# A change to a kernel

A Trainium2 kernel in raw Bass. Each change is traced through the code before it is run; then its result is given, and at the end why.

## The inputs

From the reference program:

~~~python
D_MODEL = 1024
BATCH = 1
SEQ = 1024
DEPTH = 1
DEC_BATCH = 8
DEC_SEQ = 1
PAST_LEN = 8192
PAGE_SIZE = 128
MIX_WIDTH = D_MODEL
HGRN_WIDTH = MIX_WIDTH // 2
HGRN_HEADS = 4
HGRN_DK = HGRN_WIDTH // HGRN_HEADS
HGRN_DV = HGRN_WIDTH // HGRN_HEADS
HGRN_CHUNK = 64
POOL_WIDTH = MIX_WIDTH - HGRN_WIDTH
POOL_WINDOWS = (2, 4, 8, 16)
POOL_GROUPS = len(POOL_WINDOWS)
POOL_GROUP_DIM = POOL_WIDTH // POOL_GROUPS
POOL_STATE = max(POOL_WINDOWS) - 1
IN_PROJ = 4 * HGRN_WIDTH + POOL_WIDTH
MEM_LEN = 256
X_HEADS = 4
X_HEAD_DIM = D_MODEL // X_HEADS
D_FF = -(-8 * D_MODEL // (3 * 256)) * 256
EPS = 1e-6
kernel_name = "hgrn2_pool_hybrid_decode_step"
_drawn_inputs = setup_inputs
def setup_inputs(seed: int = 0) -> dict:
    key = jax.random.key(seed)
    ks = jax.random.split(key, 24)
    f32 = jnp.float32
    nrm = lambda k, s, sc: jax.random.normal(k, s, f32) * sc
    gain = lambda k, s: 1.0 + 0.02 * jax.random.normal(k, s, f32)
    return {
        "x_prompt": nrm(ks[0], (BATCH, SEQ, D_MODEL), 1.0),
        "x_sample": nrm(ks[1], (DEC_BATCH, DEC_SEQ, D_MODEL), 1.0),
        "mem_prompt": nrm(ks[2], (BATCH, MEM_LEN, D_MODEL), 1.0),
        "state_hgrn": nrm(ks[3], (DEPTH, DEC_BATCH, HGRN_HEADS, HGRN_DK, HGRN_DV), 0.3),
        "state_pool": nrm(ks[4], (DEPTH, DEC_BATCH, POOL_STATE, POOL_WIDTH), 1.0),
        "cache_mem_k": nrm(ks[5], (DEPTH, DEC_BATCH, MEM_LEN, X_HEADS, X_HEAD_DIM), 1.0),
        "cache_mem_v": nrm(ks[6], (DEPTH, DEC_BATCH, MEM_LEN, X_HEADS, X_HEAD_DIM), 1.0),
        "g_mix": gain(ks[7], (DEPTH, D_MODEL)),
        "w_in": nrm(ks[8], (DEPTH, D_MODEL, IN_PROJ), D_MODEL ** -0.5),
        "hgrn_lb": nrm(ks[9], (DEPTH + 1, HGRN_WIDTH), 0.1),
        "hgrn_norm": gain(ks[10], (DEPTH, HGRN_WIDTH)),
        "pool_mix": nrm(ks[11], (DEPTH, POOL_GROUPS, POOL_GROUP_DIM, POOL_GROUP_DIM), POOL_GROUP_DIM ** -0.5),
        "pool_scale": gain(ks[12], (DEPTH, POOL_WIDTH)),
        "w_out": nrm(ks[13], (DEPTH, MIX_WIDTH, D_MODEL), MIX_WIDTH ** -0.5),
        "g_mem": gain(ks[14], (DEPTH, D_MODEL)),
        "w_mem_kv": nrm(ks[15], (DEPTH, D_MODEL, 2 * D_MODEL), D_MODEL ** -0.5),
        "g_cross": gain(ks[16], (DEPTH, D_MODEL)),
        "w_cq": nrm(ks[17], (DEPTH, D_MODEL, D_MODEL), D_MODEL ** -0.5),
        "w_co": nrm(ks[18], (DEPTH, D_MODEL, D_MODEL), D_MODEL ** -0.5),
        "g_ffn": gain(ks[19], (DEPTH, D_MODEL)),
        "w_ffn_in": nrm(ks[20], (DEPTH, D_MODEL, 2 * D_FF), D_MODEL ** -0.5),
        "w_ffn_out": nrm(ks[21], (DEPTH, D_FF, D_MODEL), D_FF ** -0.5),
        "g_final": gain(ks[22], (D_MODEL,)),
    }
def setup_inputs(seed=0):
    import zlib
    import numpy as np
    out = dict(_drawn_inputs(seed))
    spreads = {}
    factors = {'hgrn_norm': 8.0,
     'pool_scale': 5.286,
     'g_mem': 2.876,
     'g_cross': 8.0,
     'g_ffn': 4.561,
     'g_final': 2.816}
    for name, (base, spread) in spreads.items():
        noise = np.random.default_rng([zlib.crc32(name.encode()), seed]).standard_normal(out[name].shape)
        drawn = base * np.exp(spread * noise) if base else spread * noise
        out[name] = __import__('jax').numpy.asarray(drawn.astype(out[name].dtype))
    for name, factor in factors.items():
        out[name] = (out[name] * factor).astype(out[name].dtype)
    return out
~~~

## The kernel

This version passes the check below. Parts that the changes do not touch are left out, as marked.

~~~python
from contextlib import ExitStack
import numpy as np
import concourse.bass as bass
from concourse import mybir
from concourse.alu_op_type import AluOpType as ALU
ACT = mybir.ActivationFunctionType
F32 = mybir.dt.float32
F32R = mybir.dt.float32r
I32 = mybir.dt.int32
AX_X = mybir.AxisListType.X
P = 128
D = 1024
KB = D // P
TP = 1024
NS = 8
T = TP + NS
CH = 344
NC = T // CH
H = 4
W = 512
# ... lines 21 to 24 left out
PAST = 15
M = 256
XD = 256
# ... lines 28 to 49 left out
    n, done, scaled = 0, 4, 0
    for p in ph:
        p.first, p.done, p.scaled = n, done, scaled
# ... lines 53 to 56 left out
def hybrid_layer(nc, t):
# ... lines 58 to 60 left out
    after = {a.name: b for a, b in zip(phases, phases[1:])}
    after["in0"] = None
    TAIL = ph[f"in{FB - 1}"]
    with ExitStack() as ctx:
        def sem(name):
            return ctx.enter_context(nc.semaphore(name))
        base = 16512
        spot = [base]
        def put(name, shape, dt=F32, at=None):
            free = int(np.prod(shape[1:])) * 4
            off = spot[0] if at is None else at
            if at is None:
                spot[0] += (free + 31) // 32 * 32
            assert off + free <= 229344, (name, off + free)
            return nc.alloc_sbuf_tensor_at(name, list(shape), dt, offset=off)
# ... lines 76 to 82 left out
        ident = put("ident", [P, P])
# ... lines 84 to 89 left out
        gmem = put("gmem", [P, KB])
# ... lines 91 to 99 left out
        comb = put("comb", [P, 32])
# ... lines 101 to 104 left out
        Z = T * 4
# ... lines 106 to 122 left out
        pa = put("pa", [P, TP], at=r0 + 14 * Z)
        pb = put("pb", [P, TP], at=r0 + 15 * Z)
        utok = put("utok", [32, W], at=r0 + 13 * Z)
# ... lines 126 to 130 left out
        r2 = r0 + 16 * Z
        sqacc = put("sqacc", [P, T], at=r2)
        xnew = put("xnew", [P, 2, CH], at=r2 + Z)
        xsq = put("xsq", [P, 2, CH], at=r2 + Z + 2 * CH * 4)
        qT = put("qT", [P, KB, T], at=r0)
        o_lo = put("o_lo", [P, KB, T], F32R, at=r0)
        o_hi = put("o_hi", [P, KB, T], F32R, at=r0 + 8 * Z)
        g2 = r0 + 8 * Z
# ... lines 139 to 147 stand in the diff
        qs = put("qs", [P, KB, P], at=r2 + 24576)
        pr = put("pr", [P, H, XD], at=r2 + 24576 + 4096)
        prT = put("prT", [P, KB, P], at=r2 + 24576 + 8192)
        smax = put("smax", [P, H], at=r2 + 24576 + 13312)
        nmax = put("nmax", [P, H], at=r2 + 24576 + 13312 + 32)
        den = put("den", [P, H], at=r2 + 24576 + 13312 + 64)
        rden = put("rden", [P, H], at=r2 + 24576 + 13312 + 96)
        kc = [put(f"kc{n}", [P, D], at=g2 + 24576 + n * 4096) for n in range(2)]
        v_at = (r2 + 38400, r2 + 8192)
        vc = [[put(f"vc{g}{s}", [P, D], at=v_at[g] + s * 4096) for s in range(2)] for g in range(2)]
        raw_b = put("raw_b", [P, 2, KB, P], at=r2 + 16384)
        raw_v = put("raw_v", [P, 2, KB, P], at=r2 + 8192)
        keys = [vc[0], kc]
        ssc = put("ssc", [P, 2, NS * H], at=r2 + 38016)
        sst = put("sst", [32, 8], at=r2 + 38272)
# ... lines 163 to 169 stand in the diff
        s_lo = put("s_lo", [P, KB, T], F32R, at=r0)
        s_hi = put("s_hi", [P, KB, T], F32R, at=r0 + 8 * Z)
        acc = put("acc", [P, KB, T], at=r2)
# ... lines 173 to 179 left out
        xsq2 = put("xsq2", [P, 2, CH], at=r2 + Z)
        raw7 = [put("raw_c", [P, 2, KB, P], at=g2), raw]
        wh7 = [w_hi[n // 2][:, KP * (n % 2):KP * (n % 2 + 1), :] for n in range(4)]
        wl7 = [w_lo[n // 2][:, KP * (n % 2):KP * (n % 2 + 1), :] for n in range(4)]
        for n in range(3):
            wh7.append(put(f"wh7_{n}", [P, KP, P], F32R, at=g2 + 8192 + n * 4096)[:, :, :])
# ... lines 186 to 208 left out
        pm = ctx.enter_context(nc.psum_tensor("pm", [P, 8, 512], F32))
        bank = [pm[:, b, :] for b in range(8)]
        def wide(b0, n=2):
            return pm[:, b0:b0 + n, :].rearrange("p b c -> p (b c)")
# ... lines 213 to 218 left out
        evac = sem("evac")
# ... lines 220 to 234 left out
        rb_made = sem("rb_made")
# ... lines 236 to 248 left out
        turned = sem("turned")
# ... lines 250 to 285 left out
        sq_made = sem("sq_made")
        sq_added = sem("sq_added")
# ... lines 288 to 294 stand in the diff
        kv_turned = sem("kv_turned")
        kv_nat = sem("kv_nat")
        kn_out = sem("kn_out")
# ... lines 298 to 333 left out
        so_out = sem("so_out")
# ... lines 335 to 432 left out
        def _(sp):
            def load_stripe(p, i, s, wait=True):
# ... lines 435 to 441 left out
                src = v[:, :, bass.ds(i * step + (off + extra), P)]
                if p.name == "kv":
                    dst, arrived, _ = raw_slot(p, i, s)
                    sp.dma_start(dst, src).then_inc(arrived, 16)
                else:
                    sp.dma_start(raw[:, s, 0:kb, :], src).then_inc(raw_in[s], 16)
# ... lines 448 to 454 left out
            for n in range(9):
                t0, rows = y_block(n)
# ... lines 457 to 460 left out
            sp.dma_start(xt[8][own:rows, :], t["x_sample"].rearrange("b o d -> (b o) d")).then_inc(xt_in[2], 16)
# ... lines 462 to 534 left out
            for p in phases:
# ... lines 536 to 558 left out
                if p.name == "gu":
                    for n in range(p.stripes):
# ... lines 561 to 566 left out
                        if n == 6:
                            sp.wait_ge(utok_made, 4)
                            sp.dma_start(t["pool_prompt"][0], utok[0:PAST, :]).then_inc(stored, 16)
                            sp.dma_start(t["pool_sample"][:, PAST - 1, :], utok[PAST:PAST + NS, :]).then_inc(stored, 16)
                            sp.dma_start(t["pool_sample"][:, 0:PAST - 1, :], t["state_pool"][:, 1:PAST, :]).then_inc(stored, 16)
# ... lines 572 to 576 left out
                    sp.wait_ge(S0_made, PAIRS + 1)
                    sp.dma_start(t["hgrn_prompt"][0].rearrange("h k v -> k h v"), hg["S0"][:, :, :]).then_inc(stored, 16)
                if p.name == "cq":
# ... lines 580 to 585 stand in the diff
                        sp.wait_ge(ssc_made, 2 * b + s - 2)
                    sp.dma_start(keys[b % 2][s][:, :],
                                 k_rows[b * M + s * P:b * M + (s + 1) * P, :]).then_inc(kc_in[b % 2][s], 16)
                def load_values(n, s):
                    v_rows = t["cache_mem_v"].rearrange("b m h d -> (b m) (h d)")
# ... lines 591 to 597 stand in the diff
                                 v_rows[n * M + s * P:n * M + (s + 1) * P, :]).then_inc(vc_in[n % 2][s], 16)
                if p.name == "cq":
                    for s in range(2):
# ... lines 601 to 605 left out
                if p.name == "kv":
                    sp.wait_ge(mem_step, 6)
# ... lines 608 to 631 left out
                elif p.name != "kv":
                    with sp.Fori(at, p.stripes // 2) as i:
# ... lines 634 to 646 stand in the diff
                            load_values(n, s)
            for n, (c, k1) in enumerate(Y_SENT):
                k0 = Y_SENT[n - 1][1] + 1 if n and Y_SENT[n - 1][0] == c else 0
                part_of_y = (slice(None), slice(k0, k1 + 1), slice(c * CH, (c + 1) * CH))
                sp.wait_ge(y_made, n + 1)
                sp.dma_start(t["y_cols"][part_of_y], acc[part_of_y]).then_inc(y_out[c], 16)
# ... lines 653 to 655 left out
            sp.wait_ge(kn_out, 16)
# ... lines 657 to 672 left out
        def _(pool):
            pool.memset(ident[:, :], 0.0).then_inc(setup, 1)
# ... lines 675 to 690 left out
            pool.tensor_tensor(sel[:, :], ident[0:64, 0:NS], ident[0:64, 32:32 + NS], ALU.add).then_inc(sel_made, 1)
# ... lines 692 to 702 left out
            def v_copy(i, s):
                p_ = 2 * i + s
                pool.wait_ge(evac, ph["gu"].done)
                pool.wait_ge(turned, p_ + 1)
# ... lines 707 to 713 left out
            def sample_v():
                pool.memset(vdup[:, :, :], 0.0).then_inc(vd_made, 1)
                pool.memset(qz[:, :, :, :], 0.0).then_inc(qz_made, 1)
                pool.wait_ge(evac, ph["qfi"].done + 8 * NC)
                pool.wait_ge(vd_made, 1)
                pool.tensor_copy(vdup[:, :, 0:NS], i_[:, :, TP:T])
                pool.tensor_copy(vdup[:, :, 32:32 + NS], i_[:, :, TP:T]).then_inc(vd_made, 1)
            steps = [0]
            def pooling(g):
# ... lines 723 to 731 left out
                pool.wait_ge(evac, ph["gu"].done + NC * (g + 1))
# ... lines 733 to 758 left out
            def final_squares():
                pool.wait_ge(fprod, 3 * NC)
                pool.memset(sqfin[:, :], 0.0).then_inc(fsq_added, 1)
                def one(i, s, c, e, slot):
                    a = acc[:, bass.ds(2 * i + s, 1), c * CH:(c + 1) * CH].squeeze(1)
                    pool.wait_ge(evac, p.done + e + 1)
# ... lines 765 to 787 left out
            def sample_values():
                pool.wait_ge(evac, p.done)
# ... lines 790 to 852 left out
            for p in phases:
                if p.name == "out":
                    mixer_end()
                if p.name in ("out", "co"):
                    pool.wait_ge(evac, p.done + 1)
# ... lines 858 to 906 left out
        def _(act):
            def split_hi(p, i, s, free):
                src, arrived, count = raw_slot(p, i, s) if p.name == "kv" else raw_slot(p, 0, s)
# ... lines 910 to 914 left out
                act.activation(w_hi[s][:, :, :], src, ACT.Copy).then_inc(hi_made, 1)
# ... lines 916 to 926 left out
            def x_square(n):
                rows = y_block(n)[1]
# ... lines 929 to 931 left out
                act.activation(junk[0:rows, :], xt[n][0:rows, :], ACT.Square, accum_out=ss[0:rows, n:n + 1]).then_inc(x_sq, 1)
            def x_round(n):
                c, (k0, k1) = n // 3, PARTS[n % 3]
                act.wait_ge(x_in[n], 16)
                act.activation(x_hi[:, k0:k1, c * CH:(c + 1) * CH], xc[:, c, k0:k1, :], ACT.Copy).then_inc(x_rounded, 1)
            def x_factors(c):
                act.wait_ge(x_sq, 4 * c + 3)
                r_ = rtok[:, 3 * c:3 * c + 3]
                act.activation(r_, ss[:, 3 * c:3 * c + 3], ACT.Ln, scale=1.0 / D, bias=eps[:, 0:1]).then_inc(x_sq, 1)
# ... lines 941 to 963 left out
            def silu(h):
                act.wait_ge(evac, p.done + NC * (8 + h + 1))
                act.activation(q_[:, h, :], q_[:, h, :], ACT.Silu).then_inc(q_act, 1)
            for m in range(2, p.stripes):
# ... lines 968 to 971 left out
                if m == 5:
                    act.wait_ge(evac, p.done + 12)
# ... lines 974 to 976 left out
                    for h in range(H):
                        act.activation(f_[:, h, :], f_[:, h, :], ACT.Copy, scale=omlb[:, h:h + 1]).then_inc(k_act, 1)
# ... lines 979 to 981 left out
            def gates(i, s):
# ... lines 983 to 987 left out
                act.wait_ge(turned, n + 1)
# ... lines 989 to 998 left out
            def kv_read(i, s):
                n = 2 * i + s
                act.wait_ge(turned, n + 2)
                act.wait_ge(o_done, n + 2)
                act.activation(hg["kt"][:, :, :], bank[3].rearrange("p (h c) -> p h c", h=H), ACT.Copy)
                act.activation(hg["vt"][:, :, :], bank[4].rearrange("p (h c) -> p h c", h=H),
                               ACT.Copy).then_inc(kv_out, 1)
# ... lines 1006 to 1023 left out
            def u_rows(g):
# ... lines 1025 to 1028 left out
                act.activation(utok[0:23, g * P:(g + 1) * P], bank[4][0:23, 0:P], ACT.Copy).then_inc(utok_made, 1)
# ... lines 1030 to 1040 left out
            act.wait_ge(evac, p.done + 7 * NC)
            act.activation(g_[:, 0:3, :], g_[:, 0:3, :], ACT.Sigmoid).then_inc(g_act, 1)
            act.wait_ge(evac, p.done + 7 * NC + 2)
            act.activation(g_[:, 3, 0:2 * CH], g_[:, 3, 0:2 * CH], ACT.Sigmoid).then_inc(g_act, 1)
            def mixer_end():
                def round_a(c):
                    for h in range(H):
                        act.wait_ge(*((og_made, h + 1) if c == 0 else (og2_made, H * (c - 1) + h + 1)))
                        act.activation(y_hi[:, h, cols(c)], q_[:, h, cols(c)],
                                       ACT.Copy).then_inc(yhi_made if c == 0 else yhi2_made, 1)
# ... lines 1051 to 1057 left out
                act.wait_ge(evac, ph["gu"].done + 8 * NC)
# ... lines 1059 to 1067 left out
            def norm_factors(n):
# ... lines 1069 to 1071 left out
                act.wait_ge(evac, ph["cq"].done if n == 1 else ph["in0"].done)
                act.activation(r3_, pm[:, 3:6, 0:CH], ACT.Ln, scale=1.0 / D, bias=eps[:, 0:1]).then_inc(rb_made, 1)
                act.wait_ge(rb_made, 2 * n)
                act.activation(r3_, r3_, ACT.Exp, scale=-0.5).then_inc(rb_made, 1)
# ... lines 1076 to 1082 left out
            def memory_in():
                for n in range(2):
                    act.wait_ge(mem_in, 32)
# ... lines 1086 to 1090 left out
                act.activation(rtok[:, 9:11], ss[:, 9:11], ACT.Ln, scale=1.0 / D, bias=eps[:, 0:1]).then_inc(mem_sq, 1)
                act.wait_ge(mem_sq, 3)
                act.activation(rtok[:, 9:11], rtok[:, 9:11], ACT.Exp, scale=-0.5).then_inc(mem_sq, 1)
            def q_block(n):
                if not first(n):
                    act.wait_ge(sc_done, n)
                act.wait_ge(evac, ph["kv"].done)
                act.activation(qs[:, :, :], qT[:, :, n * P:(n + 1) * P], ACT.Copy).then_inc(qs_made, 1)
            def exps(n):
# ... lines 1100 to 1102 left out
                for h in range(H):
                    last = act.activation(pr[:, h, :], wide(0)[:, h * XD:(h + 1) * XD], ACT.Exp, scale=SCALE,
                                          bias=nmax[:, h:h + 1], accum_out=den[:, h:h + 1])
                last.then_inc(ex_made, 1)
            def keys_values(p):
                act.wait_ge(qd_zero, 1)
                act.wait_ge(evac, ph["kv"].done)
                act.activation(qdup[:, :, 0:NS], qT[:, :, TP:T], ACT.Copy)
                act.activation(qdup[:, :, 32:32 + NS], qT[:, :, TP:T], ACT.Copy).then_inc(qd_made, 1)
                for i in range(p.stripes // 2):
                    split_next(p, i, 0, False)
# ... lines 1114 to 1121 stand in the diff
                        q_block(1)
                        act.wait_ge(sq_w, NS)
                        exps(0)
                    if i < 7:
# ... lines 1126 to 1135 stand in the diff
                    act.activation(prT[:, :, :], wide(2).rearrange("p (k c) -> p k c", k=KB), ACT.Copy).then_inc(pt_out, 1)
                    if n + 1 < PAIRS:
                        exps(n + 1)
# ... lines 1139 to 1143 left out
            def silu_chunk(p, i, c, row):
                act.wait_ge(evac, p.done + 6 * i + c + 1)
                cc = row[:, c * CH:(c + 1) * CH]
                act.activation(cc, cc, ACT.Silu).then_inc(silu_made, 1)
            def token_hi(k):
                act.wait_ge(t_dve, OLD + 4 * (k // 4) + 4)
                act.wait_ge(mm_done, ph["in0"].done)
                act.activation(th[:, k, :], xf[:, k, :], ACT.Copy).then_inc(th_made, 1)
            def weight_hi(i, par, n):
# ... lines 1153 to 1160 left out
                act.activation(wh7[n], weight_part(i, par, n), ACT.Copy).then_inc(wh7_made, 1)
# ... lines 1162 to 1181 left out
            def seven(i, par):
                if late(i, par, 1):
                    weight_hi(i, par, 6)
                for c in range(2):
# ... lines 1186 to 1188 left out
                    act.activation(part[c], bank[c][:, 0:Q], ACT.Copy).then_inc(part_made, 1)
# ... lines 1190 to 1198 left out
            def group_hi(f):
                hi, _, row = group_of(f)
                act.wait_ge(sg_in[f % 8], SG_OLD[f % 8] + 16 * (f // 8 + 1))
                act.activation(hi, row, ACT.Copy).then_inc(sg_hi, 1)
# ... lines 1203 to 1209 left out
            def sample_softmax():
                act.wait_ge(ssm, 2)
                act.activation(sp_[:, :, :], bank[7][0:32, 0:M].rearrange("p (a c) -> p a c", a=2), ACT.Exp, scale=SCALE,
                               bias=sst[:, 1:2], accum_out=sst[:, 2:3]).then_inc(sex, 1)
            for p in phases[2:]:
# ... lines 1215 to 1218 left out
                    split_only(p, lambda: (norm_factors(1), memory_in()))
                elif p.name == "kv":
# ... lines 1221 to 1227 stand in the diff
                    in_head(p)
                    sevens(act, seven)
# ... lines 1230 to 1240 left out
            for third in range(NC):
                if third == 2:
                    at = phases[-1].done + 6 * LAST
                    act.wait_ge(fsq_added, 6 * LAST + 5)
                    for s in range(2):
                        act.wait_ge(evac, at + 5 + s)
# ... lines 1247 to 1249 left out
                act.activation(r_, bank[3 + third][:, 0:CH], ACT.Ln, scale=1.0 / D, bias=eps[:, 0:1]).then_inc(yfac, 1)
# ... lines 1251 to 1253 left out
        def _(dve):
            dve.memset(ss[:, :], 1.0).then_inc(chain, 1)
            dve.memset(fac[:, 1:16], 0.0).then_inc(evac, 4)
# ... lines 1257 to 1275 left out
            def spread_factors(c):
                dve.wait_ge(x_wide, c + 1)
                dve.tensor_copy(rb[:, c * CH:(c + 1) * CH], bank[6 + c % 2][:, 0:CH]).then_inc(rb_made if c == 2 else rb_part, 1)
            def first_evac(q):
                s, c = FIRST_CHUNKS[q]
                dve.wait_ge(*((rb_part, c + 1) if c < 2 else (rb_made, 1)))
                dve.wait_ge(mm_done, phases[0].done + q + 1)
                dve.tensor_tensor(proj[:, 4 + s, c * CH:(c + 1) * CH], bank[q][:, 0:CH], rb[:, c * CH:(c + 1) * CH],
                                  ALU.mult).then_inc(evac, 1)
# ... lines 1285 to 1313 left out
            def plain_evac(p, i, s, c, dst):
                dve.wait_ge(mm_done, p.done + 6 * i + 3 * s + c + 1)
                dve.tensor_tensor(dst, bank[c][:, 0:CH], rb[:, c * CH:(c + 1) * CH], ALU.mult).then_inc(evac, 1)
# ... lines 1317 to 1322 left out
            def past_sums():
                dve.wait_ge(past_turned, 1)
                for g in range(H):
                    rows = bank[4][:, g * 120:(g + 1) * 120].rearrange("p (b r) -> p b r", b=NS)
# ... lines 1327 to 1336 left out
            for m in range(2, p.stripes):
                for c in range(NC):
# ... lines 1339 to 1345 left out
                    if (m, c) == (6, 2):
                        dve.wait_ge(k_act, 1 + H)
                        dve.tensor_scalar(fs[:, :, :], f_[:, :, TP:T], -1.0, 1.0, ALU.mult, ALU.add).then_inc(fs_made, 1)
# ... lines 1349 to 1358 left out
            def decays(i, s):
# ... lines 1360 to 1365 left out
                dve.tensor_tensor(flat(hg["lf"]).rearrange("p (n c) -> p n c", c=C),
                                  b4[:, :, C - 1:C].to_broadcast([P, 8, C]), b4, ALU.subtract).then_inc(e_made, 1)
                dve.tensor_tensor(flat(hg["d"]).rearrange("p (n c) -> p n c", c=C), b4,
                                  b4[:, :, MID:MID + 1].to_broadcast([P, 8, C]), ALU.subtract).then_inc(d_made, 1)
# ... lines 1370 to 1407 left out
            dve.tensor_copy(diagonal, q_[:, :, TP:T]).then_inc(qz_made, 1)
# ... lines 1409 to 1498 left out
            def residual(p):
                at = 0 if p.name == "out" else 8 * NC
                def body(i, last):
                    for s in range(2):
                        for c in range(NC):
# ... lines 1504 to 1510 left out
                            dve.tensor_tensor(xn, bank[c][:, 0:CH], xh.bitcast(F32), ALU.add).then_inc(evac, 1)
                            dve.wait_ge(evac, p.done + e + 1)
# ... lines 1513 to 1529 left out
            def queries(p):
                split_lo((p, 0, 1))
                dve.wait_ge(rb_made, 3)
                def body(i, last):
# ... lines 1534 to 1538 left out
                                if n and not (first(i) and s == 0):
                                    split_lo(n)
                    if first(i):
# ... lines 1542 to 1560 stand in the diff
                dve.tensor_copy(rbm[:, :], bank[7][:, 0:M]).then_inc(rbm_made, 1)
                dve.wait_ge(rbm_made, 1)
            def sample_scores(i, s):
# ... lines 1564 to 1566 left out
                for h in range(H):
                    kk = keys[i % 2][s][:, h * XD:(h + 1) * XD]
                    last = dve.tensor_tensor_reduce(kk, kk, wide((2, 6)[i % 2])[:, h * XD:(h + 1) * XD], 1.0, 0.0,
                                                    ALU.mult, ALU.add, ssc[:, s, i * H + h:i * H + h + 1])
                last.then_inc(ssc_made, 1)
            def maxima(n):
                dve.wait_ge(sc_done, n + 1)
                dve.tensor_reduce(smax[:, :], wide(0).rearrange("p (h m) -> p h m", h=H), AX_X,
# ... lines 1575 to 1583 left out
            def keys_values(p):
                def turned_evac(j):
                    dve.wait_ge(mm_done, p.done + j + 1)
                    dve.tensor_tensor(kvT[:, j, :], bank[4 + j % 2][:, 0:M], rbm[:, :], ALU.mult).then_inc(evac, 1)
# ... lines 1588 to 1601 left out
            def attention():
                def outputs_(n):
                    dve.wait_ge(pv_done, n + 2)
                    src = wide(4).rearrange("p (k c) -> p k c", k=KB)
                    oh = o_hi[:, :, n * P:(n + 1) * P]
                    dve.tensor_scalar(oh, src, 1.0, None, ALU.mult).then_inc(pv_hi, 1)
                    dve.wait_ge(pv_hi, n + 1)
                    dve.tensor_tensor(o_lo[:, :, n * P:(n + 1) * P], src, oh.bitcast(F32), ALU.subtract).then_inc(pv_out, 1)
                def sample_maxima():
                    dve.wait_ge(ssc_turned, 1)
                    dve.tensor_reduce(sst[:, 0:1], bank[7][0:32, 0:M], AX_X, ALU.max).then_inc(ssm, 1)
# ... lines 1613 to 1622 left out
                for n in range(PAIRS):
# ... lines 1624 to 1629 left out
                    if n == 0:
                        dve.wait_ge(kn_out, 16)
# ... lines 1632 to 1634 left out
                    if n == 2:
                        sample_turned()
                    outputs_(n)
# ... lines 1638 to 1650 stand in the diff
                for i in range(p.stripes // 2):
                    for c in range(NC):
                        if i:
# ... lines 1654 to 1656 left out
                    for c in range(NC):
                        b = rows[i][:, c * CH:(c + 1) * CH]
                        n = NC * (n0 + i) + c + 1
                        plain_evac(p, i, 1, c, b)
                        dve.wait_ge(evac, p.done + 6 * i + 3 + c + 1)
# ... lines 1662 to 1672 left out
            def in_head(p):
# ... lines 1674 to 1676 left out
                dve.wait_ge(rb_made, 5)
# ... lines 1678 to 1755 left out
            def last_pair():
                p = phases[-1]
                split_lo((p, LAST, 1))
                for q, (s, c) in enumerate(LAST_PAIR):
                    a = acc[:, 2 * LAST + s, c * CH:(c + 1) * CH]
                    dve.wait_ge(mm_done, p.done + 6 * LAST + q + 1)
                    dve.tensor_tensor(a, bank[q % 3][:, 0:CH], a, ALU.add).then_inc(evac, 1)
# ... lines 1763 to 1771 left out
            def ffn_down(p):
# ... lines 1773 to 1776 left out
                else:
                    dve.wait_ge(acc_made, 8 * NC)
                    dve.wait_ge(evac, p.done)
                def body(i, last):
# ... lines 1781 to 1783 left out
                    for s in range(2):
                        for c in range(NC):
# ... lines 1786 to 1790 left out
                            dve.tensor_tensor(a, bank[c][:, 0:CH], add, ALU.add).then_inc(evac, 1)
                            if first:
                                dve.wait_ge(evac, p.done + e + 1)
# ... lines 1794 to 1823 left out
        def _(pe):
# ... lines 1825 to 1832 left out
            def chunk(p, i, s, c, hi, lo, kb=KB):
                if c == 0:
                    pe.wait_ge(lo_made, p.first + 2 * i + s + 1)
                pe.wait_ge(evac, p.done + 6 * i + 3 * s - 2 + c)
                stripe_chunk(p, i, s, c, hi, lo, kb)
            def spread_rows(c):
# ... lines 1839 to 1841 left out
                for n in range(3 * c, 3 * c + 3):
                    t0, rows = y_block(n)
# ... lines 1844 to 1869 left out
            for c in range(NC):
                if c == 0:
                    pe.wait_ge(lo_made, 3)
                pe.wait_ge(evac, ph["qfi"].done + 1 + c)
# ... lines 1874 to 1911 left out
            def turn(i, s):
# ... lines 1913 to 1920 left out
                last.then_inc(turned, 1)
# ... lines 1922 to 1954 left out
            def turn_sample_outputs():
                pe.wait_ge(os_made, 1)
                pe.wait_ge(kv_out, 1)
                pe.transpose(bank[4][:, 0:P], otok[:, :], ident[:, :]).then_inc(os_done, 1)
# ... lines 1959 to 1968 left out
            def turn_u(g):
                pe.wait_ge(evac, ph["gu"].done + NC * (g + 1))
                pe.transpose(bank[4][0:23, 0:P], u_[:, g, TP - PAST:T], ident[:, :]).then_inc(u_turned, 1)
# ... lines 1972 to 2004 left out
            def mixer_end():
# ... lines 2006 to 2009 left out
                pe.wait_ge(evac, ph["gu"].done + 8 * NC)
# ... lines 2011 to 2042 left out
            def seven(i, par):
# ... lines 2044 to 2061 left out
                def taken(q, head_done=None):
                    def ready(c):
                        if late(i, par, 1):
                            pe.wait_ge(quad_made, lin(i, par, 14, q + c + 1 - 14))
                        elif head_done is not None:
                            pe.wait_ge(evac, head.done + 6 * HEAD - head_done + c)
                    return ready
                prod(0, x_part(0, 0), taken(6, 2))
                prod(1, x_part(1, 0), taken(10, 0) if late(i, par, 1) else lambda c: pe.wait_ge(evac, head.done + 6 * HEAD))
                if not late(i, par, 1):
                    pe.wait_ge(tl_made, OLD + 8)
                prod(2, t_part(1), taken(12))
                prod(3, t_part(2), taken(4))
                prod(4, t_part(3), lambda c: pe.wait_ge(part_made, lin(i, par, 2, c + 1)))
# ... lines 2076 to 2087 stand in the diff
                                     ident[:, :], start=True, stop=True)
                last.then_inc(rbm_wide, 1)
            def scores_(n):
# ... lines 2091 to 2093 left out
                for h in range(H):
                    for d in range(2):
                        last = pe.matmul(wide(0)[:, h * XD:(h + 1) * XD], qs[:, 2 * h + d, :], kvT[:, 2 * h + d, :],
                                         start=(d == 0), stop=(d == 1))
# ... lines 2098 to 2105 stand in the diff
                    if b >= 2:
                        pe.wait_ge(ssc_made, 2 * b - 1)
                    for d in range(2):
                        last = pe.matmul(bank[(2, 6)[b % 2] + d][:, :], sel[:, b:b + 1].to_broadcast([64, P]),
                                         qn[:, d * 512:(d + 1) * 512], start=True, stop=True)
                    last.then_inc(sq_w, 1)
                for i in range(p.stripes // 2):
                    for s in range(2):
                        pe.wait_ge(lo_made, p.first + 2 * i + s + 1)
                        pe.wait_ge(evac, p.done + 2 * i + s - 1)
                        stripe_chunk(p, i, s, 0, m_hi, m_lo, cols=M, out=bank[4 + s][:, 0:M])
                        if i == 0 and s == 0:
                            pe.wait_ge(qd_made, 1)
                            for k in range(KB):
                                last = pe.matmul(wide(2)[0:64, k * P:(k + 1) * P], qdup[:, k, :], ident[:, :],
                                                 start=True, stop=True)
                            last.then_inc(qn_turned, 1)
                        if i and s == 0:
                            sample_q(i)
                    if i == 0:
# ... lines 2126 to 2150 stand in the diff
                                                ident[:, :])
                    last.then_inc(pt_done, 1)
                def values(n):
# ... lines 2154 to 2160 stand in the diff
                                last = pe.matmul(wide(4)[:, (2 * h + d) * P:(2 * h + d + 1) * P],
                                                 vnat[:, a, h * XD + d * P:h * XD + (d + 1) * P], prT[:, 2 * h + a, :],
                                                 start=(a == 0), stop=(a == 1))
                    last.then_inc(pv_done, 1)
                def turn_scores():
                    pe.wait_ge(ssc_made, 2 * NS + 1)
                    for a in range(2):
                        last = pe.transpose(bank[7][0:32, a * P:(a + 1) * P], ssc[:, a, :], ident[:, :])
                    last.then_inc(ssc_turned, 1)
                def turn_weights():
                    pe.wait_ge(ssm, 4)
                    for a in range(2):
                        last = pe.transpose(bank[7][:, 256 + a * 32:256 + (a + 1) * 32], sp_[:, a, :], ident[0:32, 0:32])
                    last.then_inc(sp_turned, 1)
                def sample_values(n):
                    pe.wait_ge(spz_made, n + 1)
                    for s in range(2):
# ... lines 2178 to 2188 stand in the diff
                    if 0 < n < PAIRS - 1:
                        scores_(n + 1)
# ... lines 2191 to 2196 left out
                        turn_weights()
                    for b in ((), (), (), (0,), (1, 2), (3,), (4, 5), (7,))[n]:
# ... lines 2199 to 2208 stand in the diff
                    mixer_end()
                    product(p, y_hi, y_lo, y_ready)
                elif p.name == "cq":
                    product(p, x_hi, x_lo, norm_sums(1), behind=memory_in)
                elif p.name == "kv":
                    pe.wait_ge(mem_step, 6)
# ... lines 2215 to 2246 left out
            def last_chunk(q):
# ... lines 2248 to 2250 left out
                pe.wait_ge(evac, p.done + 6 * LAST + q - 2)
# ... lines 2252 to 2257 left out
INS = ["x_prompt", "x_sample", "mem_prompt", "state_hgrn", "state_pool", "cache_mem_k", "cache_mem_v", "g_mix",
       "w_in", "hgrn_lb", "hgrn_norm", "pool_mix", "pool_scale", "w_out", "g_mem", "w_mem_kv", "g_cross", "w_cq",
       "w_co", "g_ffn", "w_ffn_in", "w_ffn_out", "g_final"]
PER_LAYER = {"state_hgrn", "state_pool", "cache_mem_k", "cache_mem_v", "g_mix", "w_in", "hgrn_norm", "pool_mix",
# ... lines 2262 to 2268 stand in the diff
    from concourse.bass_utils import run_bass_kernel_spmd
    nc = bacc.Bacc("TRN2", target_bir_lowering=False, num_devices=1)
    arrays, t = {}, {}
    for name in INS:
        arrays["in_" + name] = a = np.ascontiguousarray(inputs[name])
        t[name] = nc.dram_tensor("in_" + name, a.shape, mybir.dt.from_np(a.dtype), kind="ExternalInput").ap()
    for name, shape in OUTS:
        t[name] = nc.dram_tensor("out_" + name, shape, F32, kind="ExternalOutput").ap()
# ... lines 2277 to 2285 stand in the diff
~~~

## The check

Each version is built for the chip and then run in the instruction-level simulator with its race detector on. The run must end, and the outputs must be finite and agree with the reference within bounds. A version can fail by a data race, a semaphore race, a deadlock, NaN or inf, wrong values, a read of memory that it has not written, or a refusal by the build. The simulator fills memory that was never written with NaN and refuses most reads of bytes that still belong to an earlier tile.

## Change 1, to the kernel above

~~~diff
--- before.py
+++ after.py
@@ -139,9 +139,8 @@
         m_hi = put("m_hi", [P, KB, M], F32R, at=g2)
         m_lo = put("m_lo", [P, KB, M], F32R, at=g2 + 8192)
         mtok = put("mtok", [P, 2, D], at=g2 + 16384)
-        mf = put("mf", [P, KB, P], at=g2 + 24576)
+        memc = [put(f"memc{n}", [P, KB, P], at=(g2 + 24576, r2 + 32768)[n]) for n in range(2)]
         mjunk = put("mjunk", [P, D], at=g2 + 28672)
-        knat = put("knat", [P, 2, D], at=g2 + 16384)
         kvT = put("kvT", [P, 16, M], at=r2)
         vnat = put("vnat", [P, 2, D], at=r2 + 16384)
         rbm = put("rbm", [P, M], at=r2 + 24576 + 12288)
@@ -163,7 +162,7 @@
         qdup = put("qdup", [P, KB, 64], at=r2 + 24576)
         qn = put("qn", [64, D], F32R, at=r2 + 24576 + 4096)
         sp_ = put("sp_", [NS * H, 2, P], at=r2 + 24576 + 12288)
-        so = put("so", [3 * NS * H, D], at=r2)
+        so = put("so", [P, D], at=r2)
         smask = keep[:, 0:256].rearrange("p (b c) -> p b c", b=NS)
         spT = keep[:, 256:320].rearrange("p (a c) -> p a c", a=2)
         spz = keep[:, 320:384].rearrange("p (a c) -> p a c", a=2)
@@ -288,7 +287,7 @@
         sq_wide = sem("sq_wide")
         mem_in = sem("mem_in")
         mem_sq = sem("mem_sq")
-        mem_turned = sem("mem_turned")
+        memc_in = sem("memc_in")
         mem_step = sem("mem_step")
         rbm_wide = sem("rbm_wide")
         rbm_made = sem("rbm_made")
@@ -580,6 +579,8 @@
                     sp.wait_ge(mm_done, p.done)
                     for n in range(2):
                         sp.dma_start(mtok[:, n, :], t["mem_prompt"][0, n * P:(n + 1) * P, :]).then_inc(mem_in, 16)
+                    for n in range(2):
+                        sp.dma_start(memc[n][:, :, :], t["mem_cols"][n]).then_inc(memc_in, 16)
                 def load_keys(b, s):
                     k_rows = t["cache_mem_k"].rearrange("b m h d -> (b m) (h d)")
                     if b >= 2:
@@ -591,7 +592,7 @@
                     if n == 0:
                         sp.wait_ge(ssc_made, 2 * 6 + s + 2)
                     if n == 1:
-                        sp.wait_ge(kv_turned, 4)
+                        sp.wait_ge(kv_turned, 2)
                     if n >= 2:
                         sp.wait_ge(sv_done, 2 * n + s - 3)
                     sp.dma_start(vc[n % 2][s][:, :],
@@ -634,13 +635,13 @@
                         for s in range(2):
                             load_stripe(p, i, s)
                 if p.name == "kv":
-                    sp.wait_ge(kv_nat, 2)
-                    sp.dma_start(t["mem_k"][0].rearrange("(a p) h d -> p a (h d)", p=P), knat[:, :, :]).then_inc(kn_out, 16)
+                    sp.wait_ge(evac, p.done + KB)
+                    sp.dma_start(t["mem_k_cols"], kvT[:, 0:KB, :]).then_inc(kn_out, 16)
                     load_stripe(ph["co"], 0, 0)
                     load_stripe(ph["co"], 0, 1)
                     for s in range(2):
                         load_values(0, s)
-                    sp.wait_ge(kv_nat, 4)
+                    sp.wait_ge(kv_nat, 2)
                     sp.dma_start(t["mem_v"][0].rearrange("(a p) h d -> p a (h d)", p=P), vnat[:, :, :]).then_inc(stored, 16)
                     for n in range(1, NS):
                         for s in range(2):
@@ -1114,8 +1115,6 @@
                     if i == 0:
                         act.wait_ge(qn_turned, 1)
                         act.activation(qn[:, :], wide(2)[0:64, :], ACT.Copy).then_inc(qn_hi, 1)
-                    if i in (5, 6):
-                        natural(i - 5)
                     if i == 6:
                         q_block(0)
                     if i == 7:
@@ -1126,10 +1125,10 @@
                         split_next(p, i, 1, False)
             def natural(x):
                 act.wait_ge(kv_turned, x + 1)
-                act.activation((knat, vnat)[x // 2][:, x % 2, :], wide((0, 0, 2, 4)[x]), ACT.Copy).then_inc(kv_nat, 1)
+                act.activation(vnat[:, x, :], wide((2, 4)[x]), ACT.Copy).then_inc(kv_nat, 1)
             def attention():
-                natural(2)
-                natural(3)
+                natural(0)
+                natural(1)
                 for n in range(PAIRS):
                     act.wait_ge(pt_done, n + 1)
                     act.wait_ge(pv_done, n + 1)
@@ -1221,7 +1220,9 @@
                     keys_values(p)
                     attention()
                     act.wait_ge(sv_done, 2 * NS)
-                    act.activation(so[:, :], wide(6)[0:3 * NS * H, :], ACT.Copy).then_inc(so_out, 1)
+                    for d in range(2):
+                        rows = slice(64 * d, 64 * d + 64)
+                        act.activation(so[rows, d * 512:(d + 1) * 512], bank[6 + d][rows, :], ACT.Copy).then_inc(so_out, 1)
                 elif p.name == "co":
                     split_only(p)
                 elif p.name == "in0":
@@ -1542,19 +1543,18 @@
                         memory_in()
                 pairs(dve, p, body, peel=True)
             def memory_in():
+                dve.wait_ge(memc_in, 32)
                 for n in range(2):
-                    dve.wait_ge(mem_turned, n + 1)
-                    if n:
-                        dve.wait_ge(mem_step, 3)
-                    dve.tensor_tensor(mf[:, :, :], wide(3 + 2 * n).rearrange("p (k c) -> p k c", k=KB),
-                                      gmem[:, :].unsqueeze(2).to_broadcast([P, KB, P]), ALU.mult).then_inc(mem_step, 1)
+                    mf = memc[n]
+                    dve.tensor_tensor(mf[:, :, :], mf[:, :, :], gmem[:, :].unsqueeze(2).to_broadcast([P, KB, P]),
+                                      ALU.mult).then_inc(mem_step, 1)
                     dve.wait_ge(mem_step, 3 * n + 1)
                     mh, ml = m_hi[:, :, n * P:(n + 1) * P], m_lo[:, :, n * P:(n + 1) * P]
                     dve.tensor_copy(mh, mf[:, :, :]).then_inc(mem_step, 1)
                     dve.wait_ge(mem_step, 3 * n + 2)
                     dve.tensor_tensor(ml, mf[:, :, :], mh.bitcast(F32), ALU.subtract).then_inc(mem_step, 1)
                 dve.wait_ge(setup, 10)
-                dve.tensor_reduce(comb[0:96, :], ident[0:96, 0:96].rearrange("p (j c) -> p c j", j=3), AX_X,
+                dve.tensor_reduce(comb[:, :], ident[:, :].rearrange("p (j c) -> p c j", j=4), AX_X,
                                   ALU.add).then_inc(comb_made, 1)
                 dve.wait_ge(rbm_wide, 1)
                 dve.wait_ge(stored, 16 * 4)
@@ -1638,13 +1638,14 @@
                     if n == 1:
                         sample_normalize()
                 dve.wait_ge(so_turned, 1)
-                src = bank[7][:, 0:256].rearrange("p (k b h) -> p k b h", k=KB, h=H)
+                turned = [bank[6 + h // 2][:, 0:P].rearrange("p (k b h) -> p k b h", k=4, h=H)[:, 2 * (h % 2):2 * (h % 2) + 2, :, h]
+                          for h in range(H)]
                 for h in range(H):
-                    last = dve.tensor_copy(o_hi[:, 2 * h:2 * h + 2, TP:T], src[:, 2 * h:2 * h + 2, :, h])
+                    last = dve.tensor_copy(o_hi[:, 2 * h:2 * h + 2, TP:T], turned[h])
                 last.then_inc(so_made, 1)
                 dve.wait_ge(so_made, 1)
                 for h in range(H):
-                    last = dve.tensor_tensor(o_lo[:, 2 * h:2 * h + 2, TP:T], src[:, 2 * h:2 * h + 2, :, h],
+                    last = dve.tensor_tensor(o_lo[:, 2 * h:2 * h + 2, TP:T], turned[h],
                                              o_hi[:, 2 * h:2 * h + 2, TP:T].bitcast(F32), ALU.subtract)
                 last.then_inc(so_made, 1)
             def classical(p, row, rows, n0, between):
@@ -2076,12 +2077,6 @@
                 prod(5, t_part(0), lambda c: pe.wait_ge(quad_made, lin(i, par, 14, 1 + c)))
                 prod(6, x_part(1, 1), lambda c: pe.wait_ge(quad_made, lin(i, par, 14, 3 + c)))
             def memory_in():
-                pe.wait_ge(mem_in, 32)
-                pe.wait_ge(rb_made, 3)
-                for n in range(2):
-                    for k in range(KB):
-                        last = pe.transpose(wide(3 + 2 * n)[:, k * P:(k + 1) * P], mtok[:, n, k * P:(k + 1) * P], ident[:, :])
-                    last.then_inc(mem_turned, 1)
                 pe.wait_ge(mem_sq, 4)
                 for n in range(2):
                     last = pe.matmul(bank[7][:, n * P:(n + 1) * P], rtok[:, 9 + n:10 + n].to_broadcast([P, P]),
@@ -2098,8 +2093,7 @@
                 last.then_inc(sc_done, 1)
             def turn_kv(x):
                 for k in range(KB):
-                    last = pe.transpose(wide((0, 0, 2, 4)[x])[:, k * P:(k + 1) * P],
-                                        kvT[:, 8 * (x // 2) + k, (x % 2) * P:(x % 2 + 1) * P], ident[:, :])
+                    last = pe.transpose(wide((2, 4)[x])[:, k * P:(k + 1) * P], kvT[:, KB + k, x * P:(x + 1) * P], ident[:, :])
                 last.then_inc(kv_turned, 1)
             def keys_values(p):
                 def sample_q(b):
@@ -2126,25 +2120,19 @@
                         pe.wait_ge(qn_made, 1)
                         pe.wait_ge(comb_made, 1)
                         sample_q(0)
-                    if i == 4:
-                        pe.wait_ge(evac, p.done + 8)
-                        turn_kv(0)
-                    if i == 5:
-                        pe.wait_ge(kv_nat, 1)
-                        turn_kv(1)
                     if i == 6:
-                        pe.wait_ge(kv_nat, 2)
+                        pe.wait_ge(evac, p.done + KB)
                         scores_(0)
                 scores_(1)
                 pe.wait_ge(ssc_made, 2 * (NS - 1) + 1)
                 pe.wait_ge(evac, ph["co"].done)
-                turn_kv(2)
-                turn_kv(3)
+                turn_kv(0)
+                turn_kv(1)
             def attention():
                 def turn_p(n):
                     pe.wait_ge(p_made, n + 1)
                     if n == 0:
-                        pe.wait_ge(kv_nat, 3)
+                        pe.wait_ge(kv_nat, 1)
                     for h in range(H):
                         for a in range(2):
                             last = pe.transpose(wide(2)[:, (2 * h + a) * P:(2 * h + a + 1) * P], pr[:, h, a * P:(a + 1) * P],
@@ -2154,7 +2142,7 @@
                     pe.wait_ge(pt_out, n + 1)
                     pe.wait_ge(pv_out, n + 1)
                     if n == 0:
-                        pe.wait_ge(kv_nat, 4)
+                        pe.wait_ge(kv_nat, 2)
                     for h in range(H):
                         for d in range(2):
                             for a in range(2):
@@ -2178,11 +2166,9 @@
                         pe.wait_ge(vc_in[n % 2][s], V_BASE[n % 2] + 16 * (n // 2 + 1))
                     for d in range(2):
                         for s in range(2):
-                            g = (n + 2 * d + s) % 3
+                            g = 2 * d + s
                             last = pe.matmul(bank[6 + d][32 * g:32 * g + NS * H, :], spz[:, s, :],
-                                             vc[n % 2][s][:, d * 512:(d + 1) * 512],
-                                             start=(n + s < 2 and n == 0) or (n == 1 and s == 1),
-                                             stop=(n == NS - 1) or (n == NS - 2 and s == 0))
+                                             vc[n % 2][s][:, d * 512:(d + 1) * 512], start=n == 0, stop=n == NS - 1)
                             if d == 1:
                                 last.then_inc(sv_done, 1)
                 for n in range(PAIRS):
@@ -2199,10 +2185,11 @@
                         sample_values(b)
                     values(n)
             def sample_turn():
-                pe.wait_ge(so_out, 1)
+                pe.wait_ge(so_out, 2)
                 for k in range(KB):
-                    last = pe.matmul(bank[7][:, k * 32:(k + 1) * 32], so[:, k * P:(k + 1) * P], comb[0:96, :],
-                                     start=True, stop=True)
+                    rows = slice(64 * (k // 4), 64 * (k // 4) + 64)
+                    last = pe.matmul(bank[6 + k // 4][:, k % 4 * 32:(k % 4 + 1) * 32], so[rows, k * P:(k + 1) * P],
+                                     comb[rows, :], start=True, stop=True)
                 last.then_inc(so_turned, 1)
             for p in phases[2:]:
                 if p.name == "out":
@@ -2262,7 +2249,7 @@
              "pool_scale", "w_out", "g_mem", "w_mem_kv", "g_cross", "w_cq", "w_co", "g_ffn", "w_ffn_in", "w_ffn_out",
              "hgrn_prompt", "pool_prompt", "mem_k", "mem_v", "hgrn_sample", "pool_sample"}
 OUTS = [("y_cols", (P, KB, T)), ("hgrn_prompt", (1, 1, H, P, P)),
-        ("pool_prompt", (1, 1, PAST, W)), ("mem_k", (1, 1, M, H, XD)), ("mem_v", (1, 1, M, H, XD)),
+        ("pool_prompt", (1, 1, PAST, W)), ("mem_k_cols", (P, KB, M)), ("mem_v", (1, 1, M, H, XD)),
         ("hgrn_sample", (1, NS, H, P, P)), ("pool_sample", (1, NS, PAST, W))]
 def kernel(**inputs):
     import concourse.bacc as bacc
@@ -2277,9 +2264,13 @@
     x = np.concatenate([inputs["x_prompt"].reshape(TP, D), inputs["x_sample"].reshape(NS, D)], axis=0)
     arrays["in_x_cols"] = a = np.ascontiguousarray(x.reshape(NC, CH, KB, P).transpose(0, 3, 2, 1))
     t["x_cols"] = nc.dram_tensor("in_x_cols", a.shape, mybir.dt.from_np(a.dtype), kind="ExternalInput").ap()
+    m = inputs["mem_prompt"].reshape(2, P, KB, P)
+    arrays["in_mem_cols"] = a = np.ascontiguousarray(m.transpose(0, 3, 2, 1))
+    t["mem_cols"] = nc.dram_tensor("in_mem_cols", a.shape, mybir.dt.from_np(a.dtype), kind="ExternalInput").ap()
     t["s_rows"] = nc.dram_tensor("s_rows", (P, FB, T), F32).ap()
     hybrid_layer(nc, t)
     r = run_bass_kernel_spmd(nc, [arrays], core_ids=[0])
-    outs = [r.results[0]["out_" + name] for name, _ in OUTS]
-    y = np.ascontiguousarray(outs[0].transpose(2, 1, 0)).reshape(T, D)
-    return (y[:TP].reshape(1, TP, D), y[TP:].reshape(NS, 1, D)) + tuple(outs[1:])
+    outs = {name: r.results[0]["out_" + name] for name, _ in OUTS}
+    y = np.ascontiguousarray(outs["y_cols"].transpose(2, 1, 0)).reshape(T, D)
+    outs["mem_k_cols"] = np.ascontiguousarray(outs["mem_k_cols"].transpose(2, 1, 0)).reshape(1, 1, M, H, XD)
+    return (y[:TP].reshape(1, TP, D), y[TP:].reshape(NS, 1, D)) + tuple(outs[name] for name, _ in OUTS[1:])
~~~

### Trace

1. The hunks in order.
- SBUF map: `mf` becomes `memc[0]` at g2+24576 and `memc[1]` at r2+32768 (4096 bytes each); `knat` goes; `so` grows from 96 to 128 partitions at r2.
- Semaphores: `mem_turned` is replaced by `memc_in`.
- sp: two `memc` loads; `load_values(1)` waits `kv_turned` 2; keys are sent straight from `kvT[:, 0:KB, :]` after `evac`; mem_v waits `kv_nat` 2.
- act: `natural` has two calls, both for `vnat`; `so` is copied in two halves.
- dve: `memory_in` multiplies in place; `comb` covers 128 rows; sample outputs are read from banks 6 and 7.
- pe: the memory transposes go; `turn_kv` uses wide(2) and wide(4); `sample_values` uses `g = 2 * d + s`; `sample_turn` uses 64-row halves.
- host: `mem_cols` input, `mem_k_cols` output.

2. The space of `memc`. Each tile is 8·128·4 = 4096 bytes. `memc[0]` fills g2+24576..28672 and ends where `mjunk` starts. `memc[1]` fills r2+32768..36864, exactly the bytes of `prT`, ending where `rbm` starts. Among the printed tiles only `prT` lies there, and `acc` (r2..r2+33024) by 256 bytes, in the last phases. act writes `prT` in attention, after dve's `mem_step` 6, which pe waits for before kv, so that overlap closes.

3. Are earlier bytes under the two loads still in use? `pa` at g2+24768 overlaps `memc[0]`. The load follows `sp.wait_ge(mm_done, p.done)` for cq, so every matmul of `out` has finished; pooling, which uses `pa`, comes before those. `mtok` is loaded under the same wait. For `memc[1]`, dve waits `stored` 64 before writing `rbm`, which hints that some stored tile, perhaps `hg["S0"]`, lies near there. The placement of `hg` is left out, so a race against that outgoing DMA cannot be shown from the printed lines.

4. `memory_in` by count. `memc_in` gets 16 + 16 and dve waits 32, the full total. n=0: product makes `mem_step` 1, wait 1, copy 2, wait 2, subtract 3. n=1: product 4, wait 4, copy 5, wait 5, subtract 6. Host element [n, p, k, tok] is `m[n, tok, k, p]`, the transposed block that pe used to make. The in-place product has one element order for input and output.

5. Waits lost with the removed pe transposes: `mem_in` 32 and `rb_made` 3. pe now waits only `mem_sq` 4 and writes bank 7; act reaches that value after `mem_in`. Does act still read banks 3 to 5 when kv writes bank 4? kv starts after `mem_step` 6, and dve passes `rb_made` 3 at the head of `queries`, after act's Ln read them. Closed. dve also writes `m_hi` only after consuming cq chunks, hence after the `out` matmuls.

6. Key output. `turned_evac(j)` increments `evac` once per j, so `p.done + KB` means j = 0..7, the bytes r2..r2+8192. The host transpose(2,1,0) turns (p, k, m) into (m, k, p), feature 128k+p. Shapes of the DMA sides agree at [128, 8, 256].

7. Can `so` (r2..r2+4096) overwrite `kvT` under that DMA? dve waits `kn_out` 16 at n == 0 of attention, `sample_normalize` follows at n == 1, pe's `sample_values` waits `spz_made`, and act waits `sv_done` 16 before the copy. pe's last `scores_` precede the last `sample_values`, so the scores' reads are finished too. `load_values(1)` lands on r2+8192..16384, the value half, after both turns.

8. `kv_turned` and `kv_nat` renumbered: pe turns 0 into banks 2,3 and 1 into banks 4,5, after `ssc_made` 15 and all kv evacuations. act's `natural(0)` and `natural(1)` wait 1 and 2; `turn_p(0)` waits `kv_nat` 1 before banks 2,3; `values(0)` waits 2 before banks 4,5. No printed wait asks for 3 or 4. `scores_(0)` into banks 0,1 needs no drain of keys now; cq's reads of those banks precede kv's evacuations on dve.

9. Accumulation. (d, s) = (0,0), (0,1), (1,0), (1,1) give bank 6 quadrants 0,1 and bank 7 quadrants 2,3. `start=n == 0` opens each group once, and the Trainium skill's PSUM page says the clearing acts on bank × written quadrant, so these groups do not erase each other. n = 0, 3 and 7 all land on the same four rows groups. `sv_done` gains 2 per n: 16 at the end. `load_values(2, 0)` waits 1, when both d for s=0 are done.

10. Is an output at partition 96 legal? The earlier code used `% 3` and 96 rows, which raises the question of a builder limit at 96. The skill's TensorE page names 0/32/64/96 as column positions for a 32-wide output. How the builder infers the position is not printed, so a doubt remains without a line behind it.

11. Turning the outputs. act copies bank 6 rows 0..63 to columns 0..511 and bank 7 rows 64..127 to 512..1023; only those halves of `so` are written. pe reads rows 64·(k//4) at columns 128k: k=0 and 3 in the first half, k=4 and 7 in the second, all written. `so_out` 2 covers both. The row tiles 0 and 64 write different banks, 6 and 7, which meets the warning that row tiles may not share one. `comb[p, c]` is 1 where p % 32 == c, so the product adds s=0 and s=1. dve takes h: bank 6 + h//2, local k = 2(h%2), global 2h, column 4b+h. Correct for h = 0 and 3.

12. Step 11 leaves bank reuse after `turned`: dve reads banks 6,7 until `so_made` 2, while co's chunks use banks 0 to 2.

13. `PER_LAYER` still lists `mem_k`, which no longer exists in `t`; lines 58 to 60 are left out, and `x_cols` being outside the set fits a membership test.

14. No printed line gives a failure. The riskiest new access is the `so` copy over `kvT`, closed by `dve.wait_ge(kn_out, 16)` through `spz_made` and `sv_done`. Open doubts are the partition-96 output and the unseen former owner of r2+32768. The forecast is a pass with those reservations.

Verdict before the run: it passes the check (chance of passing: 64 in 100).

### Result

The version passed the check.

## Why change 1 passed

A near version failed with a data race:

~~~text
PsumBankConflict: PSUM bank conflict (core 0): PE WRITE(pm) and the earlier PE WRITE(pm) both use PSUM bank 7, partitions 0-31, and nothing orders them: the earlier instruction is PE instruction #3690 and engine PE is only synchronized with PE instructions through #3646. PSUM collision: two Tensor Engine matmuls from different row tiles (stationary operands at SBUF partitions 0 and 64, tiling mode 64x128) write the same PSUM bank quadrant (partitions 0-127 and 0-127) without ordering. The PE array runs different row tiles of one tiling mode concurrently; on trn2 this is NRT error 1004 (PSUM_COLLISION) at 4 or more fp32 columns per matmul and silently wrong sums at 1-2 columns.
[cut]
~~~

From that version to this one:

~~~diff
--- before.py
+++ after.py
@@ -1639,11 +1639,12 @@
                         sample_normalize()
                 dve.wait_ge(so_turned, 1)
-                src = bank[7][:, 0:256].rearrange("p (k b h) -> p k b h", k=KB, h=H)
+                turned = [bank[6 + h // 2][:, 0:P].rearrange("p (k b h) -> p k b h", k=4, h=H)[:, 2 * (h % 2):2 * (h % 2) + 2, :, h]
+                          for h in range(H)]
                 for h in range(H):
-                    last = dve.tensor_copy(o_hi[:, 2 * h:2 * h + 2, TP:T], src[:, 2 * h:2 * h + 2, :, h])
+                    last = dve.tensor_copy(o_hi[:, 2 * h:2 * h + 2, TP:T], turned[h])
                 last.then_inc(so_made, 1)
                 dve.wait_ge(so_made, 1)
                 for h in range(H):
-                    last = dve.tensor_tensor(o_lo[:, 2 * h:2 * h + 2, TP:T], src[:, 2 * h:2 * h + 2, :, h],
+                    last = dve.tensor_tensor(o_lo[:, 2 * h:2 * h + 2, TP:T], turned[h],
                                              o_hi[:, 2 * h:2 * h + 2, TP:T].bitcast(F32), ALU.subtract)
                 last.then_inc(so_made, 1)
@@ -2188,6 +2189,6 @@
                 for k in range(KB):
                     rows = slice(64 * (k // 4), 64 * (k // 4) + 64)
-                    last = pe.matmul(bank[7][:, k * 32:(k + 1) * 32], so[rows, k * P:(k + 1) * P], comb[rows, :],
-                                     start=True, stop=True)
+                    last = pe.matmul(bank[6 + k // 4][:, k % 4 * 32:(k % 4 + 1) * 32], so[rows, k * P:(k + 1) * P],
+                                     comb[rows, :], start=True, stop=True)
                 last.then_inc(so_turned, 1)
             for p in phases[2:]:
~~~

The place where it could most easily have broken is `sample_turn`. It now multiplies 64-row halves of `so`, so the stationary operands start at SBUF partitions 0 and 64: two row tiles in the mode that the message calls 64x128. pe issues all eight matmuls with no wait between them.

The rule, stated by the message and by the Trainium skill's PSUM page, is that different row tiles of one tiling mode may not write one PSUM bank quadrant without ordering. The line that keeps it is `bank[6 + k // 4][:, k % 4 * 32:(k % 4 + 1) * 32]`: k = 0 to 3 (partition 0) write bank 6, and k = 4 to 7 (partition 64) write bank 7. dve follows with `bank[6 + h // 2]`.

The near version differs only there. It sent all eight products to `bank[7][:, k * 32:(k + 1) * 32]`, and its message names bank 7 and operands at partitions 0 and 64. That the pair lies in this loop is likely; the message gives only #3690. Disjoint columns did not help, since the check is per bank quadrant.

The kernel before the change also wrote only bank 7, but with `so[:, k * P:(k + 1) * P]` and `comb[0:96, :]`, every operand starting at partition 0: one row tile. By the skill page the fault would harm a chip; not run there.

The trace in hindsight. The forecast was right. Step 11 decided it: it names row tiles 0 and 64, banks 6 and 7, and the warning they meet. Step 14 instead ranks the `so` copy over `kvT` as riskiest; that is closed as quoted.

Step 3 is right that `mtok` and the `memc` loads follow the same `sp.wait_ge(mm_done, p.done)`, but its claim that pooling, which uses `pa`, "comes before those" rests on left-out pooling lines. Step 9's "four rows groups" is loose, yet its quadrants and `sv_done` 16 recount correctly.

Steps 3, 12 and 13 rest on left-out lines. The pass settles partition 96 and `PER_LAYER` for the build, the former bytes at r2+32768 and co's bank reuse for the simulator; it settles nothing about the chip.

To carry over. When a change splits a matmul's contraction into partition halves that start at different row tiles, check that unordered products of different row tiles write different PSUM banks, because disjoint columns of one bank quadrant still collide.
